# A change to a kernel

A Trainium2 kernel in raw Bass. Each change is traced through the code before it is run; then its result is given, and at the end why.

## The inputs

From the reference program:

~~~python
D_MODEL = 1024
BATCH = 1
SEQ = 256
DEPTH = 1
GRID_W = 64
CTX_LEN = 256
EPS = 1e-6
ROPE_THETA = 10000.0
Q_BLOCK = 128
DIFF_HEADS = 4
DIFF_HEAD_DIM = 64
DIFF_V_DIM = 2 * DIFF_HEAD_DIM
DIFF_WIDTH = DIFF_HEADS * DIFF_V_DIM
DIFF_SCALE = DIFF_HEAD_DIM ** -0.5
MLA_HEADS = 4
MLA_NOPE = 128
MLA_ROPE = 64
MLA_V = 128
MLA_Q_RANK = 256
MLA_KV_RANK = 128
MLA_WIDTH = MLA_HEADS * MLA_V
MLA_SCALE = (MLA_NOPE + MLA_ROPE) ** -0.5
MIX_WIDTH = DIFF_WIDTH + MLA_WIDTH
ROPE_PAIRS = DIFF_HEAD_DIM // 4
IN_SPLITS = (DIFF_HEADS * 2 * DIFF_HEAD_DIM,
             DIFF_HEADS * 2 * DIFF_HEAD_DIM,
             DIFF_HEADS * DIFF_V_DIM,
             MLA_Q_RANK,
             MLA_KV_RANK,
             MLA_ROPE)
IN_COLS = sum(IN_SPLITS)
N_EXPERTS = 32
TOP_K = 4
D_FF = 1024
SWIGLU_LIMIT = 7.0
SWIGLU_ALPHA = 1.702
MOE_BLOCK = 128
PLE_DIM = 256
MIX_WIDTH_2 = D_MODEL
POOL_WIDTH = MIX_WIDTH_2 // 2
POOL_WINDOWS = (2, 4, 8, 16)
N_POOL_GROUPS = len(POOL_WINDOWS)
def setup_inputs(seed=0):
    out = dict(first_inputs(seed))
    for name, value in second_inputs(seed + 1).items():
        if name != "x":
            out[name + "_2"] = value
    return out
def setup_inputs(seed=0):
    import zlib
    import numpy as np
    out = dict(_drawn_inputs(seed))
    spreads = {}
    factors = {'attn_norm_w': 3.856,
     'q_norm_w': 8.0,
     'kv_norm_w': 8.0,
     'lambda_q1': 4.064,
     'lambda_q2': 64.0,
     'lambda_k2': 3.886,
     'subln_w': 12.773,
     'router_b': 26.702,
     'b1': 28.535,
     'b2': 35.641,
     'attn_sinks_2': 5.295,
     'ln1_b_2': 2.892,
     'ln2_b_2': 3.158,
     'b_ple_gate_2': 8.0,
     'ffn_norm_w': 4.26}
    for name, (base, spread) in spreads.items():
        noise = np.random.default_rng([zlib.crc32(name.encode()), seed]).standard_normal(out[name].shape)
        drawn = base * np.exp(spread * noise) if base else spread * noise
        out[name] = __import__('jax').numpy.asarray(drawn.astype(out[name].dtype))
    for name, factor in factors.items():
        out[name] = (out[name] * factor).astype(out[name].dtype)
    return out
~~~

## The kernel

This version passes the check below. Parts that the changes do not touch are left out, as marked.

~~~python
from contextlib import ExitStack
import concourse.bass as bass
from concourse import mybir
F32 = mybir.dt.float32
F32R = mybir.dt.float32r
I32 = mybir.dt.int32
U32 = mybir.dt.uint32
ALU = mybir.AluOpType
ACT = mybir.ActivationFunctionType
AX = mybir.AxisListType.X
P = 128
D = 1024
KD = D // P
T = 256
NT = T // P
# ... lines 16 to 19 left out
Q_RANK, KV_RANK, NOPE, ROPE = 256, 128, 128, 64
# ... lines 21 to 23 left out
KEYS = 2 * T
# ... lines 25 to 28 left out
ROUNDS = T // CAP
# ... lines 30 to 38 left out
SLOT = 2048
# ... lines 40 to 42 left out
ADA12 = [(f"ada{t}", k) for t in (1, 2) for k in range(KD)]
W_OUT = [("w_out", j) for j in range(4)]
FRONT = ADA0 + W_IN + MLA + ADA12 + W_OUT
PAIRS = E // 2
PAIR = [("w1", k, i) for k in range(KD) for i in range(2)] + [("w2", j, i) for j in range(4) for i in range(2)]
N_FRONT = len(FRONT)
# ... lines 49 to 61 stand in the diff
for _c, _n in CHUNK.items():
    if _n < N_BEFORE:
        SLOT_OF[_c], USE_OF[_c], AFTER[_c] = _n % SLOTS, _n // SLOTS + 1, _n - SLOTS + 1
    else:
        _m = _n - N_BEFORE
        _s, _last = FREED_BY_PAIR[_m % BACK_SLOTS]
        SLOT_OF[_c], USE_OF[_c] = _s, _last // SLOTS + 1 + _m // BACK_SLOTS + 1
# ... lines 69 to 74 left out
FRONT_TILES = (
    ["cT"] + [f"hT{k}" for k in range(KD)] + ["vecT", "ada0", "modT"]
# ... lines 77 to 81 left out
UNITS = [("d", h, t) for h in range(H) for t in range(NT)] + [("m", h, t) for h in range(H) for t in range(NT)]
def attention_order(n_units):
    order = []
    for i in range(n_units + 2):
        if i < n_units:
            order.append(("score", i))
        if 1 <= i <= n_units:
            order.append(("turn", i - 1))
        if i >= 2:
            order.append(("value", i - 2))
    return order
for _what, _u in attention_order(len(UNITS)):
    if _what == "score":
        FRONT_TILES += [f"s{_u}_{c}" for c in range(2 if UNITS[_u][0] == "d" else 1)]
    else:
        FRONT_TILES.append(f"{'pT' if _what == 'turn' else 'av'}{_u}")
    if _what == "value" and _u == 3:
        FRONT_TILES += ["ada1", "ada2"] + [f"bc{n}" for n in range(8)]
FRONT_TILES += [f"mixT{j}" for j in range(4)] + [f"wo{t}_{n}" for t in range(NT) for n in range(2)]
FRONT_TILES += [f"hfT0_{j}" for j in range(4)] + ["logits"] + [f"hfT1_{j}" for j in range(4)] + ["rank"]
UNITS2 = [(h, b) for h in range(QH // 2) for b in range(NT)]
BACK_TILES = [f"xT{j}" for j in range(4)] + [f"in{t}_{n}" for t in range(NT) for n in range(3)]
# ... lines 104 to 111 stand in the diff
        at[name] = (bank, held[bank])
        held[bank] += 1
    for part in (FRONT_TILES, BACK_TILES):
        for n, name in enumerate(part):
            put(name, n % 8)
    for n, name in enumerate([f"wide{t}_{c}" for t in range(NT) for c in range(2)]):
# ... lines 118 to 125 stand in the diff
GATE_BANKS, UP_BANKS, GATHER_BANKS, OUT_BANKS = (0, 1), (2, 3), (4, 5), (6, 7)
TURN_BANKS, SHARE_BANK, MIX_BANKS = GATE_BANKS, UP_BANKS[0], GATHER_BANKS
def build(nc, a, out):
    with ExitStack() as ctx:
        address = {}
# ... lines 131 to 137 left out
        def over(name, shape, place, skip=0):
            return nc.alloc_sbuf_tensor_at(name, shape, F32, offset=address[place] + 4 * skip)
        sems, count = {}, {}
        def sem(name):
            if name not in sems:
                sems[name] = ctx.enter_context(nc.semaphore(name))
                count[name] = 0
            return sems[name]
        banks = [ctx.enter_context(nc.psum_tensor(f"bank{i}", [P, 512], F32)) for i in range(8)]
        ring = sb("ring", [P, SLOTS, SLOT])
        ident = sb("ident", [P, P])
        ones = sb("ones", [P, P])
        xc = sb("xc", [P, 4, D])
        xn = sb("xn", [P, 4, D])
        hT = sb("hT", [P, KD, KEYS])
# ... lines 153 to 164 left out
        sq = sb("sq", [P, D])
        ropet = sq[:].rearrange("p (a c) -> p a c", a=2)
        dq = sb("dq", [P, NT, 512])
        dk = sb("dk", [P, 4, 512])
        dv = sb("dv", [P, 4, 512])
        cq = sb("cq", [P, NT, Q_RANK])
# ... lines 171 to 187 left out
        bc = sb("bc", [P, 4, D])
# ... lines 189 to 218 left out
        sg = sq[:]
        actT = dq[:].rearrange("p a (j s) -> p (a j) s", j=4)
        final_w, ln1g, ln1b, gf = (bc[:, n, :] for n in range(4))
        ln2g, ln2b = xc[:, 0, :], xc[:, 1, :]
        bands = hT[:, 4:8, :].rearrange("p g (k t) -> p g k t", k=NT)
        w_pool = cq[:].rearrange("p t (g c) -> p (t g) c", g=2)
        p_tok = ckv[:].rearrange("p (t a) c -> p t (a c)", t=NT)
# ... lines 226 to 228 left out
        x2 = xc[:, 2:4, :]
        u_tok, q_tok = dk[:, 0:2, :], dk[:, 2:4, :]
        k_tok = dq[:, 0, :].rearrange("p (t h a c) -> p t h a c", t=NT, h=KVH, a=2)
        v_tok = dq[:, 1, 0:2 * KVH * HD].rearrange("p (t c) -> p t c", t=NT)
        pool_dT = xn[:, 0, :].rearrange("p (g t) -> p g t", g=4)
        q2T = xn[:, 1, :].rearrange("p (j t) -> p j t", j=4)
        k2T = sq[:, 0:KVH * T].rearrange("p (h t) -> p h t", h=KVH)
        prob2 = dv[:, 2:4, :]
        prob2T = [dq[:, 0, :], sq[:, 512:1024]]
        soft = psum_sum[:].rearrange("p (u a) c -> p u (a c)", a=2)
# ... lines 239 to 244 stand in the diff
        first_spare = N_PROJ % SLOTS
        in_hi_a = over("in_hi_a", [P, SLOTS - KD, SLOT], "ring", first_spare * SLOT)
        in_hi_b = over("in_hi_b", [P, 2, SLOT], "bc")
        in_lo = {k: over(f"in_lo{k}", [P, SLOT], "ring", SLOT_OF["w_in", k] * SLOT) for k in range(SPLIT_FROM, KD)}
        tok_hi = over("tok_hi", [P, KD, KEYS], "xn")
        tok_lo = over("tok_lo", [P, KD, KEYS], "hT")
# ... lines 251 to 258 stand in the diff
            return sem(f"bank_full{tile_at[name][0]}")
        def drained(name):
            return sem(f"bank_drained{tile_at[name][0]}")
        def use(name):
            return tile_at[name][1]
        def bank(name):
            return banks[tile_at[name][0]]
        def claim(pe, name):
            if use(name):
                pe.wait_ge(drained(name), use(name))
            return bank(name)
        def take(eng, name):
            eng.wait_ge(full(name), use(name) + 1)
            return bank(name)
        def wait_read(eng, name):
            eng.wait_ge(drained(name), use(name) + 1)
        def stepper(eng, link):
            def step(ins, name=None, tile=None, wait=True):
                if tile is not None:
                    s, v = drained(tile), use(tile) + 1
                else:
                    s = sem(name or link)
                    count[name or link] += 1
                    v = count[name or link]
                ins.then_inc(s, 1)
                if wait:
                    eng.wait_ge(s, v)
            return step
        def ring_wait(eng, chunk):
            eng.wait_ge(sem(f"landed{SLOT_OF[chunk]}"), 16 * USE_OF[chunk])
        def slot(chunk):
# ... lines 290 to 296 stand in the diff
            elif chunk == ("ff2", 15):
                eng.wait_ge(full("wide1_1"), use("wide1_1") + 1)
            elif chunk == ("w_out2", 3):
                eng.wait_ge(full("wo21_1"), use("wo21_1") + 1)
            elif chunk == ("w_in2", 7):
                eng.wait_ge(full("in1_2"), use("in1_2") + 1)
            else:
                eng.wait_ge(sem("ring_freed"), CHUNK[chunk] + 1)
        def in_hi(k):
# ... lines 306 to 332 stand in the diff
                return a["w_ada"][0, k * P:(k + 1) * P, t * SLOT:(t + 1) * SLOT], slice(0, SLOT), None
            if kind == "w_in":
                return a["w_in"][0, k * P:(k + 1) * P, :], slice(0, IN_COLS), None
            if kind == "w_uq":
                return a["w_uq"][0].rearrange("(k p) n -> p k n", p=P), slice(0, 2 * 768), 2
            if kind == "w_ukv":
                return a["w_ukv"][0], slice(0, 1024), None
            if kind == "w1":
                return a["w1"][0, expert, k * P:(k + 1) * P, :], slice(0, SLOT), None
            if kind == "w2":
                return (a["w2"][0, expert, k * 2 * P:(k + 1) * 2 * P, :].rearrange("(k p) n -> p k n", p=P),
                        slice(0, SLOT), 2)
            if kind == "w_in2":
                return a["w_in_2"][0, k * P:(k + 1) * P, :], slice(0, IN2), None
            if kind == "ff1":
                return a["w_ff1_2"][0, :, k * 256:(k + 1) * 256].rearrange("(k p) n -> p k n", p=P), slice(0, SLOT), KD
            pairs = {"w_out2": "w_out_2", "ff2": "w_ff2_2", "w_ple": "w_ple_2", "gate": "w_ple_gate_2"}
            if kind in pairs:
                return (a[pairs[kind]][0, k * 2 * P:(k + 1) * 2 * P, :].rearrange("(k p) n -> p k n", p=P),
                        slice(0, SLOT), 2)
            if kind == "w_out":
                return a["w_out"][0, k * 2 * P:(k + 1) * 2 * P, :].rearrange("(k p) n -> p k n", p=P), slice(0, SLOT), 2
        def load_chunk(sp, chunk):
            src, cols, parts = source(*chunk)
# ... lines 357 to 362 left out
            elif AFTER[chunk] > 0:
                sp.wait_ge(sem("ring_freed"), AFTER[chunk])
            sp.dma_start(dst, src).then_inc(sem(f"landed{SLOT_OF[chunk]}"), 16)
# ... lines 366 to 376 left out
        def load_most(eng):
            wait_read(eng, "rank")
            return eng.value_load(most_i[0:1, 0:1], min_val=0, max_val=T)
        def pair_loads(sp, n, pair, which):
            for i, (kind, k, second) in enumerate(PAIR):
                src, cols, parts = source(kind, k, pair * 2 + second)
# ... lines 383 to 388 left out
                sp.dma_start(dst, src).then_inc(moe(f"landed{s}", which), 16)
# ... lines 390 to 481 left out
        def sigmoids(act, n, which):
            for half in range(2):
                cols = slice(half * 512, half * 512 + 512)
                act.wait_ge(moe("gate_clipped", which), n * 2 + (half + 1))
                act.activation(sg[:, cols], gs[:, cols], ACT.Sigmoid, scale=ALPHA).then_inc(moe("sigmoid", which), 1)
        def act_rest(act, n, which):
# ... lines 488 to 493 left out
            act.activation(selgT, banks[SHARE_BANK][:, 0:T], ACT.Copy).then_inc(moe("share_read", which), 1)
# ... lines 495 to 500 left out
        def dve_pair(dve, n, pair, which):
# ... lines 502 to 511 left out
            for half in range(2):
                cols = slice(half * 512, half * 512 + 512)
                dve.tensor_scalar(us[:, cols], banks[UP_BANKS[half]][:], LIMIT, -LIMIT, ALU.min, ALU.max)\
                    .then_inc(moe("up_clipped", which), 1)
            for half in range(2):
                cols = slice(half * 512, half * 512 + 512)
# ... lines 518 to 523 left out
                dve.tensor_tensor(us[:, cols], us[:, cols], sg[:, cols], ALU.mult).then_inc(moe("gated", which), 1)
            for c in range(2):
# ... lines 526 to 529 left out
                cols = slice(c * 512, c * 512 + 512)
                dve.tensor_tensor(out2[:, cols], banks[OUT_BANKS[c]][:], gf[:, cols], ALU.mult)\
                    .then_inc(moe("out_read", which), 1)
            for q in range(4):
                t, c = divmod(q, 2)
                dve.wait_ge(moe("mixed", which), n * 4 + (q + 1))
                cols = slice(c * 512, c * 512 + 512)
# ... lines 537 to 557 left out
        def _(pool):
# ... lines 559 to 565 left out
            for t in range(3):
                for i in range(2):
                    src = a["b_ada"][0, t * SLOT:(t + 1) * SLOT].rearrange("(q n) -> q n", q=4)
                    pool.dma_start(mrows[i:97 + i:32, t, :], src).then_inc(sem("bada_in" if t else "bada0_in"), 16)
# ... lines 570 to 583 left out
            for dst, name in ((final_w, "final_norm_w"), (ln1g, "ln1_g_2"), (ln1b, "ln1_b_2")):
                src = a[name] if name != "final_norm_w" else a[name].rearrange("(a n) -> a n", a=1)
                pool.dma_start(dst, src.broadcast_to([P, D])).then_inc(sem("norm_in"), 16)
            pool.dma_start(w_pool, a["w_pool_2"][0].rearrange("g c d -> c g d")).then_inc(sem("mix_in"), 16)
            pool.dma_start(p_tok, a["p_2"][0, 0].rearrange("(t p) c -> p t c", p=P)).then_inc(sem("mix_in"), 16)
# ... lines 589 to 597 left out
        def _(act):
            step = stepper(act, "act_link")
            def load(dst, src, name, inc=16):
                act.dma_start(dst, src).then_inc(sem(name), 16)
# ... lines 602 to 624 left out
            for k in range(SPLIT_FROM, KD):
                if k == SPLIT_FROM:
                    act.wait_ge(sem("ring_freed"), KD)
                ring_wait(act, ("w_in", k))
# ... lines 629 to 631 left out
                if k == SPLIT_FROM:
                    act.wait_ge(full("hT7"), use("hT7") + 1)
                step(act.activation(tok_hi[:, k, :].bitcast(F32R), hT[:, k, :], ACT.Copy), "in_rounded", wait=False)
# ... lines 635 to 650 left out
            for j in range(2):
                b = take(act, f"qnope{j}")
                if j == 0:
                    act.wait_ge(full("proj3_2"), use("proj3_2") + 1)
# ... lines 655 to 657 left out
            act.wait_ge(full("proj3_2"), use("proj3_2") + 1)
# ... lines 659 to 661 left out
            for what, u in attention_order(len(UNITS)):
                kind, h, t = UNITS[u]
                if what == "score":
                    for c in range(2 if kind == "d" else 1):
                        b = take(act, f"s{u}_{c}")
                        act.wait_ge(sem("neg_max"), max_no(u, c))
                        if u >= 2 and c == 0:
                            act.wait_ge(full(f"pT{u - 2}"), use(f"pT{u - 2}") + 1)
                        step(act.activation(prob[:, u % 2, c, :], b[:], ACT.Exp, bias=psum_sum[:, u, c:c + 1],
                                            accum_out=psum_sum[:, u, 2 + c:3 + c]), tile=f"s{u}_{c}")
                elif what == "turn":
                    b = take(act, f"pT{u}")
                    if u >= 2:
                        act.wait_ge(full(f"av{u - 2}"), use(f"av{u - 2}") + 1)
# ... lines 676 to 729 left out
            def transposed(name, dst, k, scale=1.0):
                b = take(act, name)
                step(act.activation(dst, b[:].rearrange("p (k t) -> p k t", k=k), ACT.Copy, scale=scale), tile=name)
            def rounded(name, dst, k=2):
                b = take(act, name)
                step(act.activation(dst.bitcast(F32R), b[:].rearrange("p (k t) -> p k t", k=k), ACT.Copy), "tile_rounded",
                     wait=False)
# ... lines 737 to 742 left out
            for t in range(NT):
                b = take(act, f"in{t}_0")
                step(act.activation(u_tok[:, t, :], b[:], ACT.Copy), tile=f"in{t}_0")
                b = take(act, f"in{t}_1")
                step(act.activation(q_tok[:, t, :], b[:], ACT.Copy), tile=f"in{t}_1")
# ... lines 748 to 752 left out
            for what, u in attention_order(len(UNITS2)):
                h, blk = UNITS2[u]
                w = (blk + 1) * P
                if what == "score":
# ... lines 757 to 760 left out
                    step(act.activation(soft[:, u, 10:12], soft[:, u, 6:8], ACT.Exp), "exp2_done")
                    if u % 2:
                        round_weights(act, 8 + u // 2)
                elif what == "turn":
                    b = take(act, f"tw{u}")
# ... lines 766 to 802 stand in the diff
        @block.vector
        def _(dve):
            step = stepper(dve, "dve_link")
            V = nc.vector
            dve.wait_ge(sem("csig_done"), 1)
# ... lines 808 to 815 left out
            for t in range(4):
                step(V.tensor_scalar(xn[:, t, :], xc[:, t, :], stat[:, 12 + t:13 + t], None, ALU.mult), "xn_done",
# ... lines 818 to 829 left out
            def modulate(k):
                wait_read(dve, f"hT{k}")
                for i in (1, 0):
                    at = hT[:, k, 0:T] if i else hT[:, k, T:KEYS]
# ... lines 834 to 873 left out
            for t in range(4):
                name = f"proj{t}_3"
                b = take(dve, name)
                at = 0 if t < 2 else Q_RANK
# ... lines 878 to 920 left out
            for what, u in attention_order(len(UNITS)):
                kind, h, t = UNITS[u]
# ... lines 923 to 928 left out
                else:
                    b = take(dve, f"av{u}")
                    at = h * P + (0 if kind == "d" else 512)
# ... lines 932 to 982 left out
            for t in range(NT):
                for n in range(2):
                    cols = slice(n * 512, n * 512 + 512)
# ... lines 986 to 994 left out
                for n in range(2):
                    cols = slice(n * 512, n * 512 + 512)
# ... lines 997 to 1050 left out
            for half in range(2):
                for t in range(NT):
                    cols = slice(half * 512, half * 512 + 512)
                    step(V.scalar_tensor_tensor(out=x2[:, t, cols], in0=x2[:, t, cols], scalar=stat[:, 6 + t:7 + t],
                                                in1=final_w[:, cols], op0=ALU.mult, op1=ALU.mult), "x2_done", wait=False)
            def rest_of(name, dst, hi, k=2):
                b = take(dve, name)
                count["rests"] = count.get("rests", 0) + 1
                dve.wait_ge(sem("tile_rounded"), count["rests"])
                step(V.tensor_tensor(dst.bitcast(F32R), b[:].rearrange("p (k t) -> p k t", k=k), hi, ALU.subtract),
                     tile=name)
# ... lines 1062 to 1073 left out
            for what, u in attention_order(len(UNITS2)):
                h, blk = UNITS2[u]
                w = (blk + 1) * P
                if what == "score":
                    if u >= 2:
                        dve.wait_ge(full(f"tw{u - 2}"), use(f"tw{u - 2}") + 1)
# ... lines 1080 to 1092 left out
                    if u == 1:
                        for j in range(2):
                            b = take(dve, f"py{j}")
                            for i in range(2):
                                g = 2 * j + i
                                src = b[:, i * T:(i + 1) * T]
# ... lines 1099 to 1110 left out
            rest_of_weights(dve, 11)
            for j in range(2):
                rest_of(f"oT{j}", x_lo[:, 4 + 2 * j:6 + 2 * j, :], x_hi[:, 4 + 2 * j:6 + 2 * j, :])
            def layer_norm(t, tiles, at, var, root, g, b_, done):
                for c in range(2):
                    cols = slice(c * 512, c * 512 + 512)
                    bk = take(dve, f"{tiles}{t}_{c}")
                    step(V.scalar_tensor_tensor(out=x2[:, t, cols], in0=x2[:, t, cols], scalar=DEEPNORM, in1=bk[:],
                                                op0=ALU.mult, op1=ALU.add), tile=f"{tiles}{t}_{c}")
                    step(V.bn_stats(bn[:, t, c, :], x2[:, t, cols]))
                step(V.bn_aggr(stat[:, 40 + 2 * t:42 + 2 * t], bn[:, t, :, :].rearrange("p c s -> p (c s)")))
                step(V.tensor_scalar(stat[:, at + t:at + t + 1], stat[:, 41 + 2 * t:42 + 2 * t], LN_EPS, None, ALU.add),
                     var)
                for c in range(2):
                    cols = slice(c * 512, c * 512 + 512)
                    step(V.scalar_tensor_tensor(out=x2[:, t, cols], in0=x2[:, t, cols], scalar=stat[:, 40 + 2 * t:41 + 2 * t],
                                                in1=g[:, cols], op0=ALU.subtract, op1=ALU.mult))
                    if c == 0:
                        dve.wait_ge(sem(root), t + 1)
# ... lines 1130 to 1159 stand in the diff
                    b = take(dve, f"gate{t}_{c}")
                    step(V.tensor_tensor(gate_z[:, n, :], b[:], b_gate[:, c * 512:(c + 1) * 512], ALU.add), "gate_in",
                         wait=False)
                if n >= 1:
# ... lines 1164 to 1171 stand in the diff
            def mm(out_, lhsT, rhs, first, last):
                return pe.matmul(out_, lhsT, rhs, start=first, stop=last, skip_group_check=True)
            def mm3(out_, lhsT, rhs, first, last):
                (ah, al), (bh, bl) = lhsT, rhs
                mm(out_, ah, bh, first, False)
                mm(out_, ah, bl, False, False)
                return mm(out_, al, bh, False, last)
# ... lines 1179 to 1182 left out
            pe.transpose(b[:, 0:16], small[0:16, :], ident[0:16, 0:16]).then_inc(full("cT"), 1)
            def ada(t, ks=range(KD)):
                name = f"ada{t}"
                b = claim(pe, name) if ks[0] == 0 else bank(name)
                for k in ks:
                    n = (name, k)
                    ring_wait(pe, n)
                    for q in range(4):
                        m = mm(b[32 * q:32 * q + 32, :], cT[:, k, :], slot(n)[:, q * 512:(q + 1) * 512],
# ... lines 1192 to 1194 left out
                if ks[-1] == KD - 1:
                    m.then_inc(full(name), 1)
                    pe.wait_ge(full(name), use(name) + 1)
# ... lines 1198 to 1200 left out
            for k in range(KD):
# ... lines 1202 to 1204 left out
                m.then_inc(full(f"hT{k}"), 1)
# ... lines 1206 to 1208 left out
            pe.transpose(b[:, 0:16], small[32:48, :], ident[32:48, 32:48]).then_inc(full("vecT"), 1)
# ... lines 1210 to 1215 left out
            def proj(b, t, c, k):
                lo = 512 * c if c < 3 else (CKV if t < 2 else CQ)
                hi = 512 * (c + 1) if c < 3 else IN_COLS
                out_ = b[:, 0:hi - lo]
# ... lines 1220 to 1225 left out
            for k in range(KD):
                if k < SPLIT_FROM:
                    ring_wait(pe, ("w_in", k))
# ... lines 1229 to 1240 left out
            pe.wait_ge(full("proj3_2"), use("proj3_2") + 1)
# ... lines 1242 to 1276 left out
            ring_wait(pe, nq)
# ... lines 1278 to 1291 left out
            pe.wait_ge(full("qnope1"), use("qnope1") + 1)
            pe.sem_inc(freed, 1)
            nk = ("w_ukv", 0)
            ring_wait(pe, nk)
            wkv = slot(nk)[:, 0:1024].rearrange("p (h c) -> p h c", h=H)
            wait_read(pe, "ckvT")
            for h in range(H):
                b = claim(pe, f"knope{h}")
                mm(b[:], wkv[:, h, 0:NOPE], ckvT, True, True).then_inc(full(f"knope{h}"), 1)
# ... lines 1301 to 1304 left out
            pe.wait_ge(full("mv3"), use("mv3") + 1)
# ... lines 1306 to 1312 left out
            for what, u in attention_order(len(UNITS)):
                kind, h, t = UNITS[u]
# ... lines 1315 to 1332 left out
                elif what == "turn":
# ... lines 1334 to 1337 left out
                    m.then_inc(full(f"pT{u}"), 1)
                else:
                    wait_read(pe, f"pT{u}")
# ... lines 1341 to 1346 left out
                if what == "value" and u == 3:
# ... lines 1348 to 1351 left out
                    for n, (third, q) in enumerate(((1, 0), (1, 1), (1, 2), (1, 3), (2, 0), (2, 1), (2, 2), (2, 3))):
                        b = claim(pe, f"bc{n}")
                        mm(b[:], ones[32 * q:32 * q + 1, :], mrows[32 * q:32 * q + 1, third, :], True, True)\
                            .then_inc(full(f"bc{n}"), 1)
# ... lines 1356 to 1367 left out
            bw = {(t, n): claim(pe, f"wo{t}_{n}") for t in range(NT) for n in range(2)}
            for t in range(NT):
                for j in range(4):
                    n_ = ("w_out", j)
                    if t == 0:
                        ring_wait(pe, n_)
# ... lines 1374 to 1384 left out
            for t in range(NT):
# ... lines 1386 to 1392 left out
                if t == 0:
                    pe.wait_ge(full("wo1_1"), use("wo1_1") + 1)
# ... lines 1395 to 1408 left out
            mm(b[:, E:2 * E], below, chosen[:, 1, :], False, True)
            mm(b[:, 2 * E:3 * E], ones[:], chosen[:, 0, :], True, False)
            mm(b[:, 2 * E:3 * E], ones[:], chosen[:, 1, :], False, True).then_inc(full("rank"), 1)
# ... lines 1412 to 1422 left out
            with pe.If(most_pe > CAP):
                with pe.Fori(1, ROUNDS) as r:
                    with pe.If(most_pe > r * CAP):
                        with pe.Fori(0, PAIRS) as pair:
                            n = (r - 1) * PAIRS + pair
                            gather(pe, n, OVER, n * 4 + 1)
                            hidden(pe, n, OVER)
                            pe_rest(pe, n, OVER, 0)
# ... lines 1431 to 1446 stand in the diff
                w = split_weights(pe, ("w_in2", k))
                wait_read(pe, f"xT{k // 2}")
                for t in range(NT):
                    for n, (lo, hi) in enumerate(parts):
                        m = mm3(bi[t, n][:, 0:hi - lo], [v[:, k, t * P:(t + 1) * P].bitcast(F32R) for v in (x_hi, x_lo)],
# ... lines 1452 to 1460 left out
            for h in range(KVH):
                for t in range(NT):
                    m = pe.transpose(b[:, h * T + t * P:h * T + (t + 1) * P],
                                     k_tok[:, t, h].rearrange("p a c -> p (a c)"), ident[:])
# ... lines 1465 to 1493 left out
            for what, u in attention_order(len(UNITS2)):
# ... lines 1495 to 1502 left out
                elif what == "turn":
                    pe.wait_ge(sem("exp2_done"), u + 1)
                    b = claim(pe, f"tw{u}")
                    for n in range(2 * (blk + 1)):
                        m = pe.transpose(b[:, n * P:(n + 1) * P], prob2[:, u % 2, n * P:(n + 1) * P], ident[:])
                    m.then_inc(full(f"tw{u}"), 1)
                else:
# ... lines 1510 to 1512 left out
                    for i in range(2):
                        for n in range(blk + 1):
                            m = mm(b[:, i * HD:(i + 1) * HD], prob2T[u % 2][:, i * w + n * P:i * w + (n + 1) * P],
                                   v_tok[:, n, kv:kv + HD], n == 0, n == blk)
                    m.then_inc(full(f"vw{u}"), 1)
            for j in range(2):
                for u in range(4 * j, 4 * j + 4):
                    wait_read(pe, f"vw{u}")
                b = claim(pe, f"oT{j}")
                for i in range(2):
                    for t in range(NT):
# ... lines 1524 to 1558 stand in the diff
                    for k in range(KD):
# ... lines 1560 to 1573 stand in the diff
                        elif t == 1 and c == 1:
                            m.then_inc(sem("wide_used"), 1)
            wide_part(0)
# ... lines 1577 to 1594 stand in the diff
    "w1", "b1", "w2", "b2", "final_norm_w", "p_2", "w_in_2", "w_pool_2", "pool_scale_2", "attn_sinks_2", "w_out_2",
    "ln1_g_2", "ln1_b_2", "w_ff1_2", "w_ff2_2", "ln2_g_2", "ln2_b_2", "w_ple_2", "w_ple_gate_2", "b_ple_gate_2",
]
def shape_tables():
    import numpy as np
    pairs, grid_w = 16, 64
    row = np.repeat(np.arange(T // grid_w, dtype=np.float32), grid_w)
    col = np.tile(np.arange(grid_w, dtype=np.float32), T // grid_w)
# ... lines 1603 to 1608 left out
    pool_bands = np.zeros((4, T, T), np.float32)
    for g, w in enumerate((2, 4, 8, 16)):
        for t in range(T):
# ... lines 1612 to 1634 left out
~~~

## The check

Each version is built for the chip and then run in the instruction-level simulator with its race detector on. The run must end, and the outputs must be finite and agree with the reference within bounds. A version can fail by a data race, a semaphore race, a deadlock, NaN or inf, wrong values, a read of memory that it has not written, or a refusal by the build. The simulator fills memory that was never written with NaN and refuses most reads of bytes that still belong to an earlier tile.

## Change 1, to the kernel above

~~~diff
--- before.py
+++ after.py
@@ -49,13 +49,15 @@
 N_MOE = PAIRS * len(PAIR)
 assert len(PAIR) == 2 * SLOTS
 BACK = ([("w_in2", k) for k in range(KD)] + [("w_out2", j) for j in range(4)]
-        + [("ff1", 0)] + [c for j in range(15) for c in (("ff1", j + 1), ("ff2", j))] + [("ff2", 15)]
-        + [("w_ple", 0)] + [("gate", j) for j in range(4)])
+        + [("w_ple", 0)] + [("ff1", 0)] + [c for j in range(15) for c in (("ff1", j + 1), ("ff2", j))] + [("ff2", 15)]
+        + [("gate", j) for j in range(4)])
 CHUNK = {c: n for n, c in enumerate(FRONT)}
 CHUNK.update({c: N_FRONT + N_MOE + n for n, c in enumerate(BACK)})
 ROUNDED = 4
 BACK_SLOTS = SLOTS - ROUNDED
 SPLIT = [c for c in BACK if c[0] != "w_ple"]
+N_RING_HI = SPLIT.index(("gate", 0))
+HELD = 3
 N_BEFORE = N_FRONT + N_MOE
 FREED_BY_PAIR = [(n % SLOTS, n) for n in range(N_BEFORE - SLOTS, N_BEFORE) if n % SLOTS < BACK_SLOTS]
 SLOT_OF, USE_OF, AFTER = {}, {}, {}
@@ -104,8 +106,8 @@
 BACK_TILES += ["kT", "qT0", "qT1", "pd0", "pd1", "py0", "py1"]
 for _what, _u in attention_order(len(UNITS2)):
     BACK_TILES += {"score": [f"sw{_u}_0", f"sw{_u}_1"], "turn": [f"tw{_u}"], "value": [f"vw{_u}"]}[_what]
-BACK_TILES += ["oT0", "oT1"] + [f"wo2{t}_{n}" for t in range(NT) for n in range(2)] + ["plT"]
-BACK_TILES += [f"h1T{j}" for j in range(4)]
+BACK_TILES += ["oT0", "oT1", "plT"] + [f"wo2{t}_{n}" for t in range(NT) for n in range(2)]
+BACK_TILES += [f"ple{t}_{c}" for t in range(NT) for c in range(2)] + [f"h1T{t}_{j}" for t in range(NT) for j in range(2)]
 def place_tiles():
     held, at = [0] * 8, {}
     def put(name, bank):
@@ -118,8 +120,8 @@
         put(name, n)
     for j in range(16):
         put(f"part{j}", 4 + j % 4)
-    for n, name in enumerate([f"ple{t}_{c}" for t in range(NT) for c in range(2)] + [f"h2T{j}" for j in range(4)]):
-        put(name, (n + 4) % 8)
+    for n, name in enumerate([f"h2T{t}_{j}" for t in range(NT) for j in range(2)]):
+        put(name, n + 4)
     for n, name in enumerate([f"gate{t}_{c}" for t in range(NT) for c in range(2)]):
         put(name, n)
     return at
@@ -239,6 +241,7 @@
         o2 = u_tok
         wide = dk[:, 0:2, :]
         pT = sq[:, 512:1024].rearrange("p (k t) -> p k t", k=2)
+        ple = xn[:, 0:2, :]
         bn = sb("bn", [P, NT, 2, 6])
         w_hi = over("w_hi", [P, ROUNDED, SLOT], "ring", BACK_SLOTS * SLOT)
         w_lo = over("w_lo", [P, BACK_SLOTS, SLOT], "ring")
@@ -251,8 +254,13 @@
         x_hi = over("x_hi", [P, KD, T], "xn", 2 * D)
         x_lo = over("x_lo", [P, KD, T], "hT")
         h_lo = over("h_lo", [P, KD, T], "hT", 4 * KEYS)
-        wide_hi = over("wide_hi", [P, 2, 512], "hT")
-        wide_lo = over("wide_lo", [P, 2, 512], "hT", 2 * 512)
+        wide_hi = over("wide_hi", [P, HELD, 512], "hT")
+        wide_lo_a = over("wide_lo_a", [P, 512], "hT", HELD * 512)
+        wide_lo_b = over("wide_lo_b", [P, 2, 512], "dk", 2 * 512)
+        wide_lo = [wide_lo_a[:], wide_lo_b[:, 0, :], wide_lo_b[:, 1, :]]
+        gate_hi_a = over("gate_hi_a", [P, 2, SLOT], "bc")
+        gate_hi_b = over("gate_hi_b", [P, SLOT], "sq")
+        gate_hi_c = over("gate_hi_c", [P, SLOT], "cq")
         gate_z = hT[:, 0:4, :]
         tile_at = place_tiles()
         def full(name):
@@ -290,7 +298,9 @@
             return ring[:, SLOT_OF[chunk], :]
         def used_wait(eng, chunk):
             kind, k = chunk
-            if kind == "ff1":
+            if kind == "w_ple":
+                eng.wait_ge(full("ple1_1"), use("ple1_1") + 1)
+            elif kind == "ff1":
                 eng.wait_ge(full(f"part{k}"), use(f"part{k}") + 1)
             elif kind == "ff2" and k < 15:
                 eng.wait_ge(sem("wide_used"), k + 1)
@@ -306,27 +316,31 @@
             n = k - SPLIT_FROM
             return in_hi_a[:, n, 0:IN_COLS] if n < SLOTS - KD else in_hi_b[:, n - (SLOTS - KD), 0:IN_COLS]
         def splits_at(j):
-            return [SPLIT.index(c) for c in (("ff1", j + 2), ("ff2", j + 1)) if c in SPLIT]
+            later = {14: [("gate", 0)], 15: [("gate", 1), ("gate", 2)]}.get(j, [])
+            return [SPLIT.index(c) for c in [("ff1", j + 2), ("ff2", j + 1)] + later if c in SPLIT]
+        def hi_of(n):
+            gate_homes = [gate_hi_a[:, 0, :], gate_hi_a[:, 1, :], gate_hi_b[:], gate_hi_c[:]]
+            return w_hi[:, n % ROUNDED, :] if n < N_RING_HI else gate_homes[n - N_RING_HI]
         def width(kind):
             return IN2 if kind == "w_in2" else SLOT
         def round_weights(act, n):
             chunk = SPLIT[n]
-            if n >= ROUNDED:
+            if ROUNDED <= n < N_RING_HI:
                 used_wait(act, SPLIT[n - ROUNDED])
             ring_wait(act, chunk)
             w = width(chunk[0])
-            act.activation(w_hi[:, n % ROUNDED, 0:w].bitcast(F32R), slot(chunk)[:, 0:w], ACT.Copy)\
+            act.activation(hi_of(n)[:, 0:w].bitcast(F32R), slot(chunk)[:, 0:w], ACT.Copy)\
                 .then_inc(sem("w_rounded"), 1)
         def rest_of_weights(dve, n):
             chunk = SPLIT[n]
             w = width(chunk[0])
             dve.wait_ge(sem("w_rounded"), n + 1)
             dve.tensor_tensor(w_lo[:, SLOT_OF[chunk], 0:w].bitcast(F32R), slot(chunk)[:, 0:w],
-                              w_hi[:, n % ROUNDED, 0:w], ALU.subtract).then_inc(sem("w_split"), 1)
+                              hi_of(n)[:, 0:w], ALU.subtract).then_inc(sem("w_split"), 1)
         def split_weights(pe, chunk):
             n = SPLIT.index(chunk)
             pe.wait_ge(sem("w_split"), n + 1)
-            return (w_hi[:, n % ROUNDED, :].bitcast(F32R), w_lo[:, SLOT_OF[chunk], :].bitcast(F32R))
+            return (hi_of(n).bitcast(F32R), w_lo[:, SLOT_OF[chunk], :].bitcast(F32R))
         def source(kind, k, expert=None):
             if kind[:3] == "ada":
                 t = int(kind[3])
@@ -766,37 +780,39 @@
                     step(act.activation(prob2T[u % 2][:, 0:2 * w], b[:, 0:2 * w], ACT.Copy), tile=f"tw{u}")
             rounded("oT0", x_hi[:, 4:6, :])
             rounded("oT1", x_hi[:, 6:8, :])
+            transposed("plT", pT, 2)
             for t in range(NT):
                 act.wait_ge(sem("var1"), t + 1)
                 step(act.activation(stat[:, 16 + t:17 + t], stat[:, 12 + t:13 + t], ACT.Sqrt), "root4_done")
+                for j in range(2):
+                    rounded(f"h1T{t}_{j}", x_hi[:, 4 * j:4 * j + 4, t * P:(t + 1) * P], 4)
                 if t == 0:
-                    for n in range(12, 15):
-                        round_weights(act, n)
-            transposed("plT", pT, 2)
-            for j in range(4):
-                rounded(f"h1T{j}", x_hi[:, 2 * j:2 * j + 2, :])
+                    round_weights(act, 12)
+                    for n in range(4):
+                        t_, c = divmod(n, 2)
+                        name = f"ple{t_}_{c}"
+                        step(act.activation(ple[:, t_, c * 512:(c + 1) * 512], take(act, name)[:], ACT.Copy), tile=name)
+            for n in (13, 14):
+                round_weights(act, n)
             for j in range(16):
                 b = take(act, f"part{j}")
                 if j >= 2:
                     act.wait_ge(sem("wide_done"), j - 1)
                 step(act.activation(wide[:, j % 2, :], b[:], ACT.Relu), tile=f"part{j}")
                 act.wait_ge(sem("squared"), j + 1)
-                if j >= 2:
-                    act.wait_ge(sem("wide_used"), j - 1)
-                step(act.activation(wide_hi[:, j % 2, :].bitcast(F32R), wide[:, j % 2, :], ACT.Copy), "wide_rounded",
+                if j >= HELD:
+                    act.wait_ge(sem("wide_used"), j - HELD + 1)
+                step(act.activation(wide_hi[:, j % HELD, :].bitcast(F32R), wide[:, j % 2, :], ACT.Copy), "wide_rounded",
                      wait=False)
                 for n in splits_at(j):
                     round_weights(act, n)
-            for n in range(44, 47):
-                round_weights(act, n)
+            round_weights(act, 47)
             preload_sqrt()
             for t in range(NT):
                 act.wait_ge(sem("var2"), t + 1)
                 step(act.activation(stat[:, 26 + t:27 + t], stat[:, 22 + t:23 + t], ACT.Sqrt), "root5_done")
-                if t == 0:
-                    round_weights(act, 47)
-            for j in range(4):
-                rounded(f"h2T{j}", x_hi[:, 2 * j:2 * j + 2, :])
+                for j in range(2):
+                    rounded(f"h2T{t}_{j}", x_hi[:, 4 * j:4 * j + 4, t * P:(t + 1) * P], 4)
             for n in range(4):
                 act.wait_ge(sem("gate_in"), n + 1)
                 step(act.activation(gate_z[:, n, :], gate_z[:, n, :], ACT.Sigmoid), "gate_done")
@@ -1130,30 +1146,30 @@
                         step(V.reciprocal(stat[:, at + 8 + t:at + 9 + t], stat[:, at + 4 + t:at + 5 + t]))
                     step(V.scalar_tensor_tensor(out=x2[:, t, cols], in0=x2[:, t, cols], scalar=stat[:, at + 8 + t:at + 9 + t],
                                                 in1=b_[:, cols], op0=ALU.mult, op1=ALU.add), done)
-            layer_norm(0, "wo2", 12, "var1", "root4_done", ln1g, ln1b, "h1_done")
-            rest_of_weights(dve, 12)
-            rest_of_weights(dve, 13)
-            layer_norm(1, "wo2", 12, "var1", "root4_done", ln1g, ln1b, "h1_done")
-            for j in range(4):
-                rest_of(f"h1T{j}", h_lo[:, 2 * j:2 * j + 2, :], x_hi[:, 2 * j:2 * j + 2, :])
+            for t in range(NT):
+                layer_norm(t, "wo2", 12, "var1", "root4_done", ln1g, ln1b, "h1_done")
+                for j in range(2):
+                    of = (slice(None), slice(4 * j, 4 * j + 4), slice(t * P, (t + 1) * P))
+                    rest_of(f"h1T{t}_{j}", h_lo[of], x_hi[of], 4)
+                rest_of_weights(dve, 12 + t)
             rest_of_weights(dve, 14)
             for j in range(16):
                 wait_read(dve, f"part{j}")
                 step(V.tensor_tensor(wide[:, j % 2, :], wide[:, j % 2, :], wide[:, j % 2, :], ALU.mult), "squared")
                 dve.wait_ge(sem("wide_rounded"), j + 1)
-                step(V.tensor_tensor(wide_lo[:, j % 2, :].bitcast(F32R), wide[:, j % 2, :], wide_hi[:, j % 2, :],
+                step(V.tensor_tensor(wide_lo[j % HELD].bitcast(F32R), wide[:, j % 2, :], wide_hi[:, j % HELD, :],
                                      ALU.subtract), "wide_done")
                 for n in splits_at(j):
                     rest_of_weights(dve, n)
-            for n in range(44, 47):
-                rest_of_weights(dve, n)
+            rest_of_weights(dve, 47)
             dve.wait_ge(sem("norm2_in"), 32)
             for t in range(NT):
                 layer_norm(t, "wide", 22, "var2", "root5_done", ln2g, ln2b, "h2_done")
-            for j in range(4):
-                rest_of(f"h2T{j}", h_lo[:, 2 * j:2 * j + 2, :], x_hi[:, 2 * j:2 * j + 2, :])
-            rest_of_weights(dve, 47)
+                for j in range(2):
+                    of = (slice(None), slice(4 * j, 4 * j + 4), slice(t * P, (t + 1) * P))
+                    rest_of(f"h2T{t}_{j}", h_lo[of], x_hi[of], 4)
             dve.wait_ge(sem("b_gate_in"), 16)
+            wait_read(dve, "ple1_1")
             for n in range(5):
                 if n < 4:
                     t, c = divmod(n, 2)
@@ -1164,8 +1180,7 @@
                     t, c = divmod(n - 1, 2)
                     cols = slice(c * 512, c * 512 + 512)
                     dve.wait_ge(sem("gate_done"), n)
-                    b = take(dve, f"ple{t}_{c}")
-                    step(V.tensor_tensor(gate_z[:, n - 1, :], gate_z[:, n - 1, :], b[:], ALU.mult))
+                    step(V.tensor_tensor(gate_z[:, n - 1, :], gate_z[:, n - 1, :], ple[:, t, cols], ALU.mult))
                     step(V.tensor_tensor(x2[:, t, cols], x2[:, t, cols], gate_z[:, n - 1, :], ALU.add), "out_done")
         @block.tensor
         def _(pe):
@@ -1431,16 +1446,24 @@
                             pe.wait_ge(moe("y_added", OVER), 4 * n + 5)
             pe.wait_ge(moe("mixed", MAIN), 4 * PAIRS)
             pe.sem_inc(sem("moe_used"), 1)
-            def turn_tokens(name, src, ready, by_tile=True):
+            def turn_one(name, src, ready, t):
+                for j in range(2):
+                    pe.wait_ge(sem(ready), NT * t + 1 + j)
+                    b = claim(pe, f"{name}{t}_{j}")
+                    for i in range(4):
+                        k = 4 * j + i
+                        m = pe.transpose(b[:, i * P:(i + 1) * P], src[:, t, k * P:(k + 1) * P], ident[:])
+                    m.then_inc(full(f"{name}{t}_{j}"), 1)
+            def turn_tokens(name, src, ready):
                 for j in range(4):
-                    pe.wait_ge(sem(ready), NT + 1 + j // 2 if by_tile else NT * (1 + j // 2))
+                    pe.wait_ge(sem(ready), NT * (1 + j // 2))
                     b = claim(pe, f"{name}{j}")
                     for kk in range(2):
                         for t in range(NT):
                             k = 2 * j + kk
                             m = pe.transpose(b[:, kk * T + t * P:kk * T + (t + 1) * P], src[:, t, k * P:(k + 1) * P], ident[:])
                     m.then_inc(full(f"{name}{j}"), 1)
-            turn_tokens("xT", x2, "x2_done", False)
+            turn_tokens("xT", x2, "x2_done")
             parts = [(0, 512), (512, 1024), (1024, 1280)]
             bi = {(t, n): claim(pe, f"in{t}_{n}") for t in range(NT) for n in range(3)}
             for k in range(KD):
@@ -1524,35 +1547,51 @@
                         k = 2 * j + i
                         m = pe.transpose(b[:, i * T + t * P:i * T + (t + 1) * P], o2[:, t, k * P:(k + 1) * P], ident[:])
                 m.then_inc(full(f"oT{j}"), 1)
-            def by_pairs(kind, tiles, src, ready, by_tile=False):
-                bw = {(t, n): claim(pe, f"{tiles}{t}_{n}") for t in range(NT) for n in range(2)}
-                order = ([(t, n, j) for t in range(NT) for n in range(2) for j in range(4)] if by_tile else
-                         [(t, n, j) for t in range(NT) for j in range(4) for n in range(2)])
-                for t, n, j in order:
-                    if t == 0 and n == 0:
-                        for name in ready(j):
-                            wait_read(pe, name)
-                    w = [v.rearrange("p (k n) -> p k n", k=2) for v in split_weights(pe, (kind, j))]
-                    for kk in range(2):
-                        k = 2 * j + kk
-                        m = mm3(bw[t, n][:], [v[:, k, t * P:(t + 1) * P].bitcast(F32R) for v in src],
-                                [v[:, kk, n * 512:(n + 1) * 512] for v in w], k == 0, k == KD - 1)
+            def turn_p():
+                b = claim(pe, "plT")
+                for k in range(2):
+                    for t in range(NT):
+                        m = pe.transpose(b[:, k * T + t * P:k * T + (t + 1) * P], p_tok[:, t, k * P:(k + 1) * P], ident[:])
+                m.then_inc(full("plT"), 1)
+            def pair_product(out_, kind, j, t, n, src):
+                w = [v.rearrange("p (k n) -> p k n", k=2) for v in split_weights(pe, (kind, j))]
+                for kk in range(2):
+                    k = 2 * j + kk
+                    m = mm3(out_, [v[:, k, t * P:(t + 1) * P].bitcast(F32R) for v in src],
+                            [v[:, kk, n * 512:(n + 1) * 512] for v in w], k == 0, k == KD - 1)
+                return m
+            turn_p()
+            bw = {(t, n): claim(pe, f"wo2{t}_{n}") for t in range(NT) for n in range(2)}
+            for j in range(4):
+                wait_read(pe, ["py0", "py1", "oT0", "oT1"][j])
+                for n in range(2):
+                    m = pair_product(bw[0, n][:], "w_out2", j, 0, n, (x_hi, x_lo))
                     if j == 3:
-                        m.then_inc(full(f"{tiles}{t}_{n}"), 1)
-                    elif t == 1 and n == 1:
+                        m.then_inc(full(f"wo20_{n}"), 1)
+            for n in range(2):
+                for j in range(4):
+                    m = pair_product(bw[1, n][:], "w_out2", j, 1, n, (x_hi, x_lo))
+                    if j == 3:
+                        m.then_inc(full(f"wo21_{n}"), 1)
+                    elif n == 1:
                         m.then_inc(freed, 1)
-            by_pairs("w_out2", "wo2", (x_hi, x_lo), lambda j: [["py0"], ["py1"], ["oT0"], ["oT1"]][j])
-            b = claim(pe, "plT")
-            for k in range(2):
-                for t in range(NT):
-                    m = pe.transpose(b[:, k * T + t * P:k * T + (t + 1) * P], p_tok[:, t, k * P:(k + 1) * P], ident[:])
-            m.then_inc(full("plT"), 1)
-            turn_tokens("h1T", x2, "h1_done")
+            turn_one("h1T", x2, "h1_done", 0)
+            ring_wait(pe, ("w_ple", 0))
+            wait_read(pe, "plT")
+            w = slot(("w_ple", 0)).rearrange("p (k n) -> p k n", k=2)
+            for t in range(NT):
+                for c in range(2):
+                    b = claim(pe, f"ple{t}_{c}")
+                    for k in range(2):
+                        m = mm(b[:], pT[:, k, t * P:(t + 1) * P], w[:, k, c * 512:(c + 1) * 512], k == 0, k == 1)
+                    m.then_inc(full(f"ple{t}_{c}"), 1)
+            turn_one("h1T", x2, "h1_done", 1)
             sums = {(t, c): claim(pe, f"wide{t}_{c}") for t in range(NT) for c in range(2)}
             def wide_part(j):
                 if j == 0:
-                    for i in range(4):
-                        wait_read(pe, f"h1T{i}")
+                    for t in range(NT):
+                        for i in range(2):
+                            wait_read(pe, f"h1T{t}_{i}")
                 w = [v.rearrange("p (k n) -> p k n", k=KD) for v in split_weights(pe, ("ff1", j))]
                 b = claim(pe, f"part{j}")
                 for i in range(2):
@@ -1560,14 +1599,16 @@
                         m = mm3(b[:, i * T:(i + 1) * T], [v[:, k, i * P:(i + 1) * P] for v in w],
                                 [v[:, k, :].bitcast(F32R) for v in (x_hi, h_lo)], k == 0, k == KD - 1)
                 m.then_inc(full(f"part{j}"), 1)
-            def wide_sum(j):
-                pe.wait_ge(sem("wide_done"), j + 1)
+            def wide_sum(j, tokens):
+                if 0 in tokens:
+                    pe.wait_ge(sem("wide_done"), j + 1)
                 w = [v.rearrange("p (k n) -> p k n", k=2) for v in split_weights(pe, ("ff2", j))]
-                for t in range(NT):
+                for t in tokens:
                     for c in range(2):
                         for kk in range(2):
                             at = kk * T + t * P
-                            m = mm3(sums[t, c][:], [v[:, j % 2, at:at + P].bitcast(F32R) for v in (wide_hi, wide_lo)],
+                            m = mm3(sums[t, c][:],
+                                    [v[:, at:at + P].bitcast(F32R) for v in (wide_hi[:, j % HELD, :], wide_lo[j % HELD])],
                                     [v[:, kk, c * 512:(c + 1) * 512] for v in w], j == 0 and kk == 0, j == 15 and kk == 1)
                         if j == 15:
                             m.then_inc(full(f"wide{t}_{c}"), 1)
@@ -1577,18 +1618,20 @@
             for j in range(16):
                 if j < 15:
                     wide_part(j + 1)
-                wide_sum(j)
-            ring_wait(pe, ("w_ple", 0))
-            wait_read(pe, "plT")
-            w = slot(("w_ple", 0)).rearrange("p (k n) -> p k n", k=2)
-            for t in range(NT):
-                for c in range(2):
-                    b = claim(pe, f"ple{t}_{c}")
-                    for k in range(2):
-                        m = mm(b[:], pT[:, k, t * P:(t + 1) * P], w[:, k, c * 512:(c + 1) * 512], k == 0, k == 1)
-                    m.then_inc(full(f"ple{t}_{c}"), 1)
-            turn_tokens("h2T", x2, "h2_done")
-            by_pairs("gate", "gate", (x_hi, h_lo), lambda j: [f"h2T{j}"], by_tile=True)
+                wide_sum(j, range(NT) if j < 16 - HELD else [0])
+            for j in range(16 - HELD, 16):
+                wide_sum(j, [1])
+            bw = {(t, n): claim(pe, f"gate{t}_{n}") for t in range(NT) for n in range(2)}
+            turn_one("h2T", x2, "h2_done", 0)
+            for t in range(NT):
+                for n in range(2):
+                    for j in range(4):
+                        if n == 0 and j % 2 == 0:
+                            wait_read(pe, f"h2T{t}_{j // 2}")
+                        if t == 0 and n == 1 and j == 2:
+                            turn_one("h2T", x2, "h2_done", 1)
+                        m = pair_product(bw[t, n][:], "gate", j, t, n, (x_hi, h_lo))
+                    m.then_inc(full(f"gate{t}_{n}"), 1)
 INPUTS = [
     "x", "c", "ctx", "c_ctx", "w_ada", "b_ada", "attn_norm_w", "w_in", "q_norm_w", "kv_norm_w", "w_uq", "w_ukv",
     "lambda_q1", "lambda_k1", "lambda_q2", "lambda_k2", "subln_w", "w_out", "ffn_norm_w", "router_w", "router_b",
~~~

### Trace

1. Hunks in order.
- BACK: `("w_ple", 0)` moves to index 12, ahead of ff1. `N_RING_HI`, `HELD = 3` are new.
- BACK_TILES: plT before wo2, then ple, then h1T per token tile. `place_tiles`: h2T per token tile in banks 4 to 7.
- Buffers: `ple` over xn, `wide_hi` three deep, `wide_lo` split over hT and dk, gate high parts over bc, sq and cq.
- `used_wait` gains w_ple. `splits_at`, `hi_of`, `round_weights`, `rest_of_weights`, `split_weights` follow.
- ACT: plT, per-tile h1T, ple copies, held wide, h2T. DVE: layer norm interleaved with the rests, and ple from SBUF.
- PE: `turn_one`, `turn_p`, `pair_product`, ple moved early, t=1 sums of the last three parts deferred, gate loop rewritten.

2. Ring numbering. SPLIT holds w_in2 0-7, w_out2 8-11, ff1 0 at 12, ff1 j+1 at 13+2j, ff2 j at 14+2j, ff2 15 at 43, gates 44-47. So `N_RING_HI` is 44. `splits_at(0)` gives 15, 16; `splits_at(13)` gives 41, 42; `splits_at(14)` gives 43, 44; `splits_at(15)` gives 45, 46; then 47. The order is unbroken on ACT and DVE, so `w_rounded` and `w_split` counts match.

3. Do held ff2 13, 14, 15 lose their high parts? They are n = 40, 42, 43, in w_hi places 0, 2, 3; 41 takes place 1, and gates no longer use w_hi. Rounding 42 waits for SPLIT[38], ff2 12, `wide_used` 13. `wide_sum(12)` still runs both tiles, so 13 arrives. Rounding 43 waits on ff1 14, `part14`. Nothing is overwritten.

4. Loads. Twelve slots (24 = 2 * SLOTS) less four leave eight back slots. Gate 0 is BACK index 45, eight after ff2 11; gate 2 (47) follows ff2 12. By slot placement neither needs a held sum. w_ple is index 12; its successor, index 20, is ff1 4, and `used_wait` for w_ple is `full("ple1_1")`, which PE raises before `wide_part(0)`. The load code's own waits are left out.

5. w_out2 frees. The new loop increments `freed` for t=1, n=1, j=0..2, three times, as the old `elif t == 1 and n == 1` did. wo20 and wo21 each get one full per bank. The counts agree.

6. Banks. xT takes indices 0-3, in 4-9, kT to py1 10-16, the eight attention units 17-48, oT 49-50, plT 51 (bank 3), wo2 52-55 (4-7), ple 56-59 (0-3), h1T 60-63 (4-7). h1T0_0 in bank 4 needs wo20_0 drained; h1T1_0 in bank 6 needs wo21_0. wide follows ple in 0-3, part follows h1T in 4-7, gate follows wide in 0-3.

7. First layer norm: does the interleaving cycle? PE: all w_out2 products, `turn_one(...,0)`, ple, `turn_one(...,1)`. DVE: norm 0, rest of h1T0, rest 12, norm 1. PE's first turn needs `h1_done` 1 and 2, from norm 0, and its banks from wo20. ACT rounds h1T0, then chunk 12, then copies ple, then `var1` 2. The ple copies wait on PE work that needs plT, the loaded w_ple and free banks, and stands behind `turn_one(...,0)`. `turn_one(...,1)` waits for 3 and 4. No engine waits on a later step of another; `sums` are claimed after both turns.

8. x_hi is rewritten for t=0 while x_hi was an operand of w_out2. `turn_one("h1T", ..., 0)` follows every w_out2 matmul on PE, and matmuls start and complete in program order (the Trainium skill, "TensorE: Matmul & The Clock Gate"). `take` on full h1T0_0 therefore orders ACT behind them.

9. Wide parts. At j=3 ACT waits `wide_used` 1, at j=15 for 13, both raised by undeferred sums. Before reusing a wide_hi place ACT also has `wide_done` j-1, so DVE's read of j-3 is over. wide_hi is 1536 floats, wide_lo_a the next 512, ending where h_lo begins. wide_lo_b lies on q_tok, whose transposes precede on PE. The final `wide_sum(j, [1])` for 13, 14, 15 skips the `wide_done` wait, but the t=0 call made it.

10. Gate homes. gate_hi_a is all of bc; ln1g and ln1b are last read in norm 1, which precedes `squared` 15 on DVE with step waits. gate_hi_b is 2048 floats from sq, which has 1024, so it runs on into what follows; dq is the next printed allocation. gate_hi_c is 2048 floats from cq, which has 512; the neighbours are among the omitted lines, so what lies there stays undecided.

11. Gate stage, PE. After the deferred sums:
`bw = {(t, n): claim(pe, f"gate{t}_{n}") for t in range(NT) for n in range(2)}`
then `turn_one("h2T", x2, "h2_done", 0)`. `claim` is an engine wait: `pe.wait_ge(drained(name), use(name))`. Which tile must be drained for gate1_0? wide is placed by `put(name, n)`, so wide1_0 is bank 2 and wide1_1 bank 3. part and h2T use only 4-7. gate1_0 is put next in bank 2, so its use number equals wide1_0's plus one, and the claim needs wide1_0 to be drained.

12. Who drains wide1_0? Only `layer_norm(1, "wide", ...)`, through `tile=f"{tiles}{t}_{c}"`. DVE's loop is now:
`layer_norm(t, "wide", 22, ...)`, then for j `rest_of(f"h2T{t}_{j}", ...)`.
At t=0 DVE finishes norm 0, draining wide0_0 and wide0_1, then enters `rest_of("h2T0_0", ...)`. Its `take` waits for `full("h2T0_0")`; it also waits for ACT's rounding, which itself takes the same bank.

13. Who raises `full("h2T0_0")`? Only the last transpose of `turn_one("h2T", x2, "h2_done", 0)`, which stands behind all four claims on PE. PE passes gate0_0 and gate0_1, then stops at gate1_0 for bank 2. DVE stops before norm 1, which alone would drain bank 2. ACT stops in `rounded("h2T0_0")`. Could another increment fill bank_drained2? Its count is exact: one per tile in that bank, and every earlier tile's one is already counted in the use number. The ring closes: PE on DVE's norm 1, DVE on PE's turn 0.

14. Does timing matter? No: each engine executes these waits in its own program order. The deleted code turned all h2T tokens before claiming the gate banks, with both norms ahead of the rests; that order had no such ring.

15. Weighing. The cycle of PE, DVE and ACT over bank 2 is certain on every schedule. The overrun of gate_hi_c past cq is only possible trouble, with its neighbours unseen. The forecast is a hang at the gate claims in the final stage.

Verdict before the run: it deadlocks (chance of passing: 3 in 100).

### Result

The version deadlocked.

~~~text
DeadlockException: Deadlock detected!
simulate(): machine quiescent with 8 timeline(s) still parked — deadlock:
  Core 0: DVE waits for PE, PE waits for DVE.
  The program has branches, so an instruction said to be still to come may never run.
  Core 0: DVE is stuck at I-3500 (EventSemaphore, just before kernel.py:1076): bank_full4 (Sem132) is 28 and must be >= 29. PE I-6812 (Matmult, kernel.py:1455) would add 1, but comes 5 instructions after I-6807, where PE is stuck.
  Core 0: PE is stuck at I-6807 (EventSemaphore, just before kernel.py:1455): bank_drained2 (Sem115) is 25 and must be >= 26. DVE I-3508 (TensorScalarPtr, kernel.py:1134) would add 1, but comes 5 instructions after I-3500, where DVE is stuck.
  Core 0: PL is stuck at I-6961 (EventSemaphore, just after kernel.py:610): barrier_Pool_Activation_PE_DVE_SP_gather (Sem96) is 0 and must be >= 4. ACT I-6952 (Drain, just after kernel.py:818) would add 1, but comes 15 instructions after I-2033, where ACT is stuck; 3 more instructions would add to it.
  Core 0: SP is stuck at I-1092 (DMACopy, kernel.py:568): out_done (Sem136) is 0 and must be >= 1. DVE I-3549 (TensorTensor, kernel.py:1184) would add 1, but comes 27 instructions after I-3500, where DVE is stuck; 3 more instructions would add to it.
  Core 0: ACT is stuck at I-2033 (Activation, kernel.py:749): bank_full4 (Sem132) is 28 and must be >= 29. PE I-6812 (Matmult, kernel.py:1455) would add 1, but comes 5 instructions after I-68
~~~

## Trying a fix

Steps 11 to 13 found it: PE needs `bank_drained2` 26 at the gate1_0 claim, DVE needs `bank_full4` 29 for h2T0_0. The printed ACT wait is also 29; its line is cut. Each gate bank must be claimed at its first product, leaving gate1 behind both turns.

~~~diff
--- before.py
+++ after.py
@@ -1622,8 +1622,8 @@
             for j in range(16 - HELD, 16):
                 wide_sum(j, [1])
-            bw = {(t, n): claim(pe, f"gate{t}_{n}") for t in range(NT) for n in range(2)}
             turn_one("h2T", x2, "h2_done", 0)
             for t in range(NT):
                 for n in range(2):
+                    b = claim(pe, f"gate{t}_{n}")
                     for j in range(4):
                         if n == 0 and j % 2 == 0:
@@ -1631,5 +1631,5 @@
                         if t == 0 and n == 1 and j == 2:
                             turn_one("h2T", x2, "h2_done", 1)
-                        m = pair_product(bw[t, n][:], "gate", j, t, n, (x_hi, h_lo))
+                        m = pair_product(b[:], "gate", j, t, n, (x_hi, h_lo))
                     m.then_inc(full(f"gate{t}_{n}"), 1)
 INPUTS = [
~~~

Turn 0 needs only norm 0, and gate0_0 and gate0_1 need banks 0 and 1, which norm 0 drains. Turn 1 stands before the gate1 claims, so DVE can reach norm 1 and drain banks 2 and 3. No count or tile order changes. The remaining risk is a hidden overlap in the gate homes, chiefly `gate_hi_c` running past cq into allocations not printed, or with `b_gate`, whose place is left out. Chance of passing: 85 in 100.

The patched version passed the check.

The pass confirms that the ring is gone; it says nothing certain of a chip, where the patched version was not run. The patch cures the fault and keeps the alternation by token tile, giving up only the batched claim. "must be claimed at its first product" is too strong, and so is the forecast's "so" from turn 1: claims placed just after turn 0 would already let DVE reach norm 1.

## Why change 1 failed

The rule comes from the code: `claim` is a wait on PE, and a wait holds everything behind it on its engine, so no claim may stand ahead of the work that its own drain depends on. Before the change both norms stood ahead of the rests on DVE, so all four wide banks were drained without any h2T transpose. The waits are part of the program, so a chip would be expected to hang too; not run.

The trace in hindsight. The forecast of a deadlock was right, and steps 11 to 13 decided it. One detail of step 13 is wrong: `full("h2T0_0")` is raised by the fourth of the eight transposes of `turn_one("h2T", x2, "h2_done", 0)`, not by its last, which raises `full("h2T0_1")`. Both stand behind the claims, so the ring is the same. Step 10 left open where `gate_hi_c` runs past cq, because the neighbours are left out. The patched version keeps that line, so its pass settles the doubt for the simulator only. Step 4 rested partly on the omitted waits of the loader, and said so.

To carry over. When a change reorders the work of engines that wait for each other, check every bank claim, above all those taken in one batch: no claim may wait for a drain that itself depends on work standing behind that claim on the claiming engine.
